# A change to a kernel

A Trainium2 kernel in raw Bass. Each change is traced through the code before it is run; then its result is given, and at the end why.

## The inputs

From the reference program:

~~~python
D_MODEL = 1024
BATCH = 1
SEQ = 512
DEPTH = 2
N_EVEN = (DEPTH + 1) // 2
N_ODD = DEPTH // 2
ALPHA = (2.0 * DEPTH) ** 0.25
BETA = (8.0 * DEPTH) ** -0.25
LN_EPS = 1e-5
NEG_INF = -1e30
D_S5 = D_MODEL // 2
S5_GROUP = 16
S5_GROUPS = D_S5 // S5_GROUP
S5_STATE = 64
DT_MIN = 0.001
DT_MAX = 0.1
D_CONV = D_MODEL // 2
CONV_WIDTH = 31
EVEN_IN = D_S5 + 2 * D_CONV
HEAD_DIM = 64
N_HEADS = D_MODEL // HEAD_DIM
N_KV_HEADS = 4
GQA = N_HEADS // N_KV_HEADS
CMP_LEN = 32
CMP_STRIDE = 16
SEL_LEN = 64
N_SELECT = 16
WINDOW = 512
Q_BLOCK = 64
FORCE_BONUS = 1e4
ROPE_THETA = 10000.0
Q_WIDTH = N_HEADS * HEAD_DIM
KV_WIDTH = N_KV_HEADS * HEAD_DIM
GATE_WIDTH = 3 * N_HEADS
ODD_IN = Q_WIDTH + 6 * KV_WIDTH + GATE_WIDTH
N_EXPERTS = 64
TOP_K = 8
D_EXPERT = D_MODEL // 4
D_SHARED = D_MODEL // 4
ROUTE_SCALE = 2.5
EXPERT_BLOCK = 128
kernel_name = "s5_conformer_nsa_moe_hybrid"
~~~

The reference program's inputs, by name, type and shape:

~~~text
x: float32 [1, 512, 1024]
ev_w_in: float32 [1, 1024, 1536]
ev_b_in: float32 [1, 1536]
s5_lam_re: float32 [1, 32, 64]
s5_lam_im: float32 [1, 32, 64]
s5_log_dt: float32 [1, 32]
s5_b_re: float32 [1, 32, 64, 16]
s5_b_im: float32 [1, 32, 64, 16]
s5_c_re: float32 [1, 32, 16, 64]
s5_c_im: float32 [1, 32, 16, 64]
s5_d: float32 [1, 32, 16]
s5_w_glu: float32 [1, 512, 512]
s5_b_glu: float32 [1, 512]
cv_w: float32 [1, 31, 512]
cv_b: float32 [1, 512]
cv_ln_g: float32 [1, 512]
cv_ln_b: float32 [1, 512]
ev_w_out: float32 [1, 1024, 1024]
od_w_in: float32 [1, 1024, 2608]
cmp_w_k: float32 [1, 32, 64, 64]
cmp_w_v: float32 [1, 32, 64, 64]
cmp_pe_k: float32 [1, 32, 64]
cmp_pe_v: float32 [1, 32, 64]
od_w_out: float32 [1, 1024, 1024]
ln1_g: float32 [2, 1024]
ln1_b: float32 [2, 1024]
ln2_g: float32 [2, 1024]
ln2_b: float32 [2, 1024]
router_w: float32 [2, 1024, 64]
router_b: float32 [2, 64]
ex_w_gate: float32 [2, 64, 1024, 256]
ex_w_up: float32 [2, 64, 1024, 256]
ex_w_down: float32 [2, 64, 256, 1024]
sh_w_gate: float32 [2, 1024, 256]
sh_w_up: float32 [2, 1024, 256]
sh_w_down: float32 [2, 256, 1024]
~~~

## The kernel

This version passes the check below. Parts that the changes do not touch are left out, as marked.

~~~python
from contextlib import ExitStack
import numpy as np
from concourse import mybir
from concourse.bass import IndirectOffsetOnAxis, ds
BF16 = mybir.dt.bfloat16
F32, F32R, U32, I32 = mybir.dt.float32, mybir.dt.float32r, mybir.dt.uint32, mybir.dt.int32
ALU, ACT, AX = mybir.AluOpType, mybir.ActivationFunctionType, mybir.AxisListType
class Names:
    pass
P = 128
SEQ, D, NT = 512, 1024, 4
KC = D // P
E, TOPK, DE = 64, 8, 256
HC = DE // P
ALPHA, EPS, ROUTE_SCALE = 4.0 ** 0.25, 1e-5, 2.5
HP = P // 2
STEPS, SLOTS = 3, 4
MIN_ROUNDS, MAX_ROUNDS = SEQ * TOPK // P // SLOTS, 31
# ... lines 19 to 21 left out
class Part:
    def __init__(self, nc, name):
        self.nc, self.name, self.stack, self.sems = nc, name, ExitStack(), []
    def __enter__(self):
        return self
    def __exit__(self, *exc):
        done = self.stack.__exit__(*exc)
        if exc[0] is None and self.sems:
            self.nc.clear_and_free_semaphores(self.sems)
            self.nc.all_engine_barrier()
        return done
    def sb(self, name, shape, dtype=F32):
        return self.stack.enter_context(self.nc.sbuf_tensor(f"{self.name}_{name}", shape, dtype))
    def ps(self, name, shape, dtype=F32):
        return self.stack.enter_context(self.nc.psum_tensor(f"{self.name}_{name}", shape, dtype))
    def sem(self, name):
        self.sems.append(self.nc.alloc_semaphore(f"{self.name}_{name}"))
        return self.sems[-1]
class Chain:
    def __init__(self, sem):
        self.sem, self.count = sem, 0
    def mark(self, instruction):
        instruction.then_inc(self.sem, 1)
        self.count += 1
        return self.count
    def link(self, engine, instruction):
        engine.wait_ge(self.sem, self.mark(instruction))
def emit_transposes(pe, x_sb, ident, banks, done, evacuated):
    for c in range(KC):
        if c >= 2:
            pe.wait_ge(evacuated[c % 2], c // 2)
        for i in range(NT):
            mm = pe.transpose(banks[c % 2][:, i * P:(i + 1) * P],
                              x_sb[:, i, :].rearrange("t (k c) -> t c k", c=KC)[:, c, :], ident)
        mm.then_inc(done, 1)
# ... lines 57 to 63 stand in the diff
        owner_id = s.sb("owner_id", [1, NBT], I32)
        last_round = s.sb("last_round", [E, 1], I32)
        per_slot = 2 * KC * DE + HC * D
        weights = s.sb("weights", [P, (SLOTS - 1) * per_slot])
        wide = g.wide[:].rearrange("p k d -> p (k d)")
        spaces = [weights[:, j * per_slot:(j + 1) * per_slot] for j in range(SLOTS - 1)] + [wide[:, 0:per_slot]]
# ... lines 70 to 88 left out
        scores, biased, rest, sel, gate, pos = [early[:, q * NT * E:(q + 1) * NT * E].rearrange("p (i e) -> p i e", i=NT) for q in range(6)]
        posT, selT, gateT = [early[0:E, 6 * NT * E + q * SEQ:6 * NT * E + (q + 1) * SEQ] for q in range(3)]
        flat_xgT = xgT[:].rearrange("p k t -> p (k t)")
        rw = flat_xgT[:, 0:KC * E].rearrange("p (c e) -> p c e", c=KC)
        gleft = flat_xgT[:, KC * E:KC * E + NT * NBT].rearrange("p (i b) -> p i b", i=NT)
        rb = s.sb("rb", [P, E])
        top = s.sb("top", [P, NT, 8])
# ... lines 96 to 103 left out
        large, small, spilt = s.sb("large", [E, NBT]), s.sb("small", [E, NBT]), s.sb("spilt", [E, NBT])
        owner, ownbase, below = s.sb("owner", [E, NBT]), s.sb("ownbase", [E, NBT]), s.sb("below", [E, NBT])
# ... lines 106 to 113 stand in the diff
        nchunk_ready, incl_done, owner_ready = s.sem("nchunk_ready"), s.sem("incl_done"), s.sem("owner_ready")
        ids_done, below_ready, rank_done = s.sem("ids_done"), s.sem("below_ready"), s.sem("rank_done")
# ... lines 116 to 131 left out
        half_done, folded, summed, stored = s.sem("half_done"), s.sem("folded"), s.sem("summed"), s.sem("stored")
        adds = Chain(s.sem("adds"))
        dve_steps = Chain(s.sem("dve_steps"))
        block = s.stack.enter_context(nc.Block())
        def load_gu(sp, e, j):
            for k, src in enumerate((w["ex_w_gate"], w["ex_w_up"])):
                sp.dma_start(wgu[j][:, k], src[layer, ds(e, 1)].rearrange("o (p c) f -> p (o c) f", c=KC)).then_inc(gu_landed[j], 16)
        def load_dn(sp, e, j):
            sp.dma_start(wdn[j][:, :, :], w["ex_w_down"][layer, ds(e, 1)].rearrange("o (p c) n -> p (o c) n", c=HC)).then_inc(dn_landed[j], 16)
        def rounds(eng):
            eng.wait_ge(owners, 2)
            last = eng.value_load(last_round[0:1, 0:1], min_val=MIN_ROUNDS - 1, max_val=MAX_ROUNDS - 1)
# ... lines 144 to 156 left out
            return k == STEPS - 1 and not (type(t) is int and t < 0)
        def later(t, k, n):
# ... lines 159 to 172 stand in the diff
                load_gu(sp, e, j)
                load_dn(sp, e, j)
# ... lines 175 to 217 left out
            if out is None:
                sp.wait_ge(summed, 1)
                g.load_wide(sp, w["od_w_in_heads"].rearrange("(p c) f -> p c f", c=KC)[:, :, 0:D])
            else:
                for i in range(NT):
                    norm.wait_tile(sp, i)
# ... lines 224 to 226 left out
        def _(pool):
# ... lines 228 to 261 left out
            for t, last in rounds(pool):
                for k in range(STEPS):
                    if not last:
                        gather_next(t, k)
# ... lines 266 to 280 stand in the diff
                for k in range(a, b):
                    mm = pe.matmul(bG[:, :], g.xT[:, k, i * P:(i + 1) * P], sgu[:, :, k, :],
                                   start=(k == 0), stop=(k == KC - 1))
                if b == KC:
                    mm.then_inc(sh_gu_done, 1)
# ... lines 286 to 354 left out
            def down(t, k):
# ... lines 356 to 366 left out
                for half in range(2):
                    cols = slice(half * 512, (half + 1) * 512)
                    for n in range(HC):
                        if not paired(t, k):
                            mm = pe.matmul(bY[half][:, :], hidT[:, n, :], wdn[j][:, n, cols], start=(n == 0), stop=(n == HC - 1))
                        else:
                            for h in range(2):
# ... lines 374 to 382 stand in the diff
                    pe.matmul(bS[:, i * E:(i + 1) * E], c["ones"], sel[:, j, :], start=False, stop=(j == i - 1))
# ... lines 384 to 394 stand in the diff
                pe.transpose(bX[0][0:E, i * P:(i + 1) * P], pos[:, i, :], c["ident"])
                mm = pe.transpose(bX[1][0:E, i * P:(i + 1) * P], gate[:, i, :], c["ident"])
            mm.then_inc(tt_done, 1)
# ... lines 398 to 404 stand in the diff
                pe.matmul(bX[0][:, i * NBT:(i + 1) * NBT], posT[:, i * P:(i + 1) * P], owner[:], start=True, stop=False)
                pe.matmul(bX[0][:, i * NBT:(i + 1) * NBT], c["negones"][0:E, :], ownbase[:], start=False, stop=True)
                mm = pe.matmul(bX[1][:, i * NBT:(i + 1) * NBT], gateT[:, i * P:(i + 1) * P], owner[:], start=True, stop=True)
            mm.then_inc(tab_done, 1)
            pe.wait_ge(below_ready, 1)
# ... lines 410 to 417 stand in the diff
            slot_list(-1, 2)
            shared_gate_up(2, 0, 4)
            slot_list(0, 0)
            shared_gate_up(2, 4, 8)
# ... lines 422 to 425 left out
            shared_gate_up(3, 0, 8)
# ... lines 427 to 449 left out
            for i in range(NT):
                if i >= 2:
                    pe.wait_ge(folded, i - 1)
                for r in range(ON_PE):
                    pe.wait_ge(landed[i][r // 2], 16)
                    for h in range(2):
                        mm = pe.matmul(bsum[i % 2][h][:, :], c["ident"], pieces[4 * i + r // 2][:, r % 2, h * 512:(h + 1) * 512],
                                       start=(r == 0), stop=(r == ON_PE - 1))
# ... lines 458 to 468 stand in the diff
                    act.wait_ge(sh_hid_ready, i)
                act.activation(sil[:], bG[:, 0:DE], ACT.Silu).then_inc(sh_silu_ready, 1)
            def shared_copy_hidden(i):
# ... lines 472 to 474 left out
                act.activation(hidT[:].rearrange("p c t -> p (c t)"), bH[:, 0:DE], ACT.Copy).then_inc(sh_hidT_ready, 1)
            def copy_rows(t, k):
                act.wait_ge(xT_done, step_no(t, k) + 1)
                act.activation(xgT[:, 0:4, :].rearrange("p k t -> p (k t)"), bX[0][:, :], ACT.Copy).then_inc(xT_a, 1)
# ... lines 479 to 484 left out
            def copy_hidden(t, k):
                act.wait_ge(hidT_done, step_no(t, k) + 1)
                act.activation(hidT[:].rearrange("p c t -> p (c t)"), bH[:, 0:DE], ACT.Copy).then_inc(hidT_ready, 1)
            def scale(t, k):
# ... lines 489 to 493 left out
                act.activation(y[k][:, 0:512], bY[0][:, :], ACT.Copy, scale=sgate[k][:, 0:1]).then_inc(y_a, 1)
            shared_silu(0)
            act.wait_ge(tab_done, 1)
            act.activation(entry[:, :, :, 6], bX[1][:, 0:NT * NBT].rearrange("p (i b) -> p i b", i=NT), ACT.Copy).then_inc(gate_hi, 1)
            act.wait_ge(rank_done, 1)
            act.activation(entry[:, :, :, 5], bL[:, 0:NT * NBT].rearrange("p (i b) -> p i b", i=NT), ACT.Copy).then_inc(tables, 1)
# ... lines 500 to 513 left out
            for t, last in rounds(act):
                for k in range(STEPS):
                    copy_hidden(t, k)
                    if not last or k + 1 < STEPS:
                        silu(*later(t, k, 1))
                    if not last or k + 2 < STEPS:
                        copy_rows(*later(t, k, 2))
                    scale(t, k)
            for i in range(NT):
# ... lines 523 to 531 stand in the diff
                    dve.wait_ge(sh_hidT_done, i)
                dve.tensor_tensor(hid[:], sil[:], bG[:, DE:2 * DE], ALU.mult).then_inc(sh_hid_ready, 1)
            def shared_sum(i):
# ... lines 535 to 537 left out
                for h in range(2):
                    cols = slice(h * 512, (h + 1) * 512)
                    last = dve.scalar_tensor_tensor(g.x[:, i, cols], g.x[:, i, cols], ALPHA, bY[h][:, :],
                                                    ALU.mult, ALU.add)
                last.then_inc(acc_ready, 1)
            def one_hot(t, k):
# ... lines 544 to 546 left out
                if not paired(t, k):
                    dve.tensor_tensor(hot[:], c["slotno"].unsqueeze(1).to_broadcast([P, NT, P]),
                                      posb[:, :, ds(slot(t, k), 1)].to_broadcast([P, NT, P]), ALU.is_equal).then_inc(hot_ready, 1)
                else:
                    for h in range(2):
                        last = dve.tensor_tensor(hot2[h][:, :, HP * h:HP * h + HP], c["slotno"][:, 0:HP].unsqueeze(1).to_broadcast([P, NT, HP]),
                                                 posb[:, :, ds(slot(t, k) + h, 1)].to_broadcast([P, NT, HP]), ALU.is_equal)
                    last.then_inc(hot_ready, 1)
            def take_list(t, k):
# ... lines 556 to 560 left out
                dve.tensor_scalar(free1[:], bL[:, 9:10], 1.0, c["negtrash"], ALU.subtract, ALU.mult).then_inc(listed_ready, 1)
                dve.wait_ge(listed_ready, b + 1)
                dve.tensor_tensor(idx[k][:], listed[k][:, 0:2], free1[:].to_broadcast([P, 2]), ALU.add).then_inc(idx_ready, 1)
# ... lines 564 to 570 left out
            def copy_rows(t, k):
                dve.wait_ge(xT_done, step_no(t, k) + 1)
                dve.tensor_copy(xgT[:, 4:8, :].rearrange("p k t -> p (k t)"), bX[1][:, :]).then_inc(xT_v, 1)
# ... lines 574 to 579 left out
            def scale(t, k):
# ... lines 581 to 584 left out
                    dve.wait_ge(scattered[k], 16 * uses(t, k))
                dve.tensor_scalar(y[k][:, 512:1024], bY[1][:, :], sgate[k][:, 0:1], None, ALU.mult).then_inc(y_v, 1)
# ... lines 587 to 601 stand in the diff
            dve.tensor_reduce(nchunk[:], over[:], AX.X, ALU.add).then_inc(nchunk_ready, 1)
            dve.tensor_tensor(pos.rearrange("p i e -> p (i e)"), bS[:, 0:NT * E],
                              sel.rearrange("p i e -> p (i e)"), ALU.mult).then_inc(pos_ready, 1)
            link(dve.tensor_tensor(gate, scores, sel, ALU.mult))
            link(dve.tensor_reduce(gsum[:], gate, AX.X, ALU.add))
            link(dve.reciprocal(ginv[:], gsum[:]))
            for i in range(NT):
                last = dve.tensor_scalar(gate[:, i, :], gate[:, i, :], ginv[:, i:i + 1], ROUTE_SCALE, ALU.mult, ALU.mult)
            last.then_inc(gate_ready, 1)
# ... lines 611 to 621 left out
            dve.wait_ge(dve_steps.sem, dve_steps.count - 1)
# ... lines 623 to 630 left out
            link(dve.tensor_tensor(small[:], small[:], spilt[:], ALU.add))
            dve.tensor_tensor(owner[:], large[:], small[:], ALU.add).then_inc(owner_ready, 1)
# ... lines 633 to 639 stand in the diff
            dve.wait_ge(tt_done, 1)
            dve.tensor_copy(posT, bX[0][0:E, :]).then_inc(tt_ready, 1)
            dve.tensor_copy(gateT, bX[1][0:E, :]).then_inc(tt_ready, 1)
            dve.tensor_scalar(selT, bX[0][0:E, :], 0.5, None, ALU.is_gt).then_inc(tt_ready, 1)
            dve.wait_ge(tab_done, 1)
            dve.tensor_copy(posb[:, :, 0:NBT], bX[0][:, 0:NT * NBT].rearrange("p (i b) -> p i b", i=NT)).then_inc(tables, 1)
            gates = bX[1][:, 0:NT * NBT].rearrange("p (i b) -> p i b", i=NT)
# ... lines 647 to 693 left out
            for i in range(NT):
                dve.wait_ge(half_done, i + 1)
                for h in range(2):
                    cols = slice(h * 512, (h + 1) * 512)
                    last = adds.mark(dve.tensor_tensor(g.x[:, i, cols], g.x[:, i, cols], bsum[i % 2][h][:, :], ALU.add))
                dve.wait_ge(adds.sem, last)
                dve.sem_inc(folded, 1)
                for r in range(ON_PE, TOPK):
                    if r < TOPK - 1:
                        adds.link(dve, add_row(i, r))
                    else:
                        add_row(i, r).then_inc(summed, 1)
                dve.wait_ge(summed, i + 1)
# ... lines 707 to 743 left out
def make_wide(nc, g):
    g.wide = nc.alloc_sbuf_tensor("wide", [P, KC, D], F32)
    g.wide_landed = nc.alloc_semaphore("wide_landed")
    loads = []
    def load_wide(sp, source):
        loads.append(source)
# ... lines 750 to 776 stand in the diff
    def dve_tile(self, dve, i):
        for h in range(2):
            last = self.steps.mark(dve.bn_stats(self.stats[:, i, h, :], self.g.x[:, i, h * 512:(h + 1) * 512]))
        dve.wait_ge(self.steps.sem, last)
        dve.bn_aggr(self.mv[:, i, :], self.stats[:, i, :, :]).then_inc(self.mv_ready, 1)
        dve.wait_ge(self.mv_ready, i + 1)
        dve.scalar_tensor_tensor(self.g.x[:, i, :], self.g.x[:, i, :], self.mv[:, i, 0:1], self.gamma[:],
# ... lines 784 to 846 stand in the diff
LC = P // GS
NCH = SEQ // LC
NPAIR = (TAPS + 1) // 2
# ... lines 850 to 854 left out
for _name, _n in (("b_in", 12), ("b_glu", 4), ("cv_b", 4), ("ln_g", 4), ("ln_b", 4), ("taps", CT * 2 * NPAIR),
# ... lines 856 to 858 left out
NCOLS = COLS["ident2"][1]
# ... lines 860 to 874 left out
def even_mixer(nc, g, w, yT):
    with Part(nc, "even") as outer:
        e = Names()
        cols = outer.sb("cols", [P, NCOLS])
        e.cols = cols
# ... lines 880 to 893 left out
def even_in_project(nc, g, w, e):
    with Part(nc, "evin") as s:
# ... lines 896 to 904 left out
        bank = [s.ps(f"bank{k}", [P, 512]) for k in range(8)]
        win_landed = [s.sem(f"win_landed{k}") for k in range(3)]
        cols_loaded, bc_loaded, cleared, bdiag_ready = s.sem("cols_loaded"), s.sem("bc_loaded"), s.sem("cleared"), s.sem("bdiag_ready")
        xt_done, xt_a, xt_v = s.sem("xt_done"), s.sem("xt_copied_act"), s.sem("xt_copied_dve")
        done, u_ready, u_stored, u_moved = s.sem("product_done"), s.sem("u_ready"), s.sem("u_stored"), s.sem("u_moved")
# ... lines 910 to 914 left out
        dve_steps = Chain(s.sem("dve_steps"))
        col = e.col
        block = s.stack.enter_context(nc.Block())
# ... lines 918 to 920 left out
        def _(sp):
# ... lines 922 to 924 left out
            sp.dma_start(e.cols[:], w["columns"]).then_inc(cols_loaded, 16)
# ... lines 926 to 941 left out
        def _(pool):
            pool.memset(e.bdiag[:], 0.0).then_inc(cleared, 1)
            for k in range(2):
                pool.memset(e.h2[k][:, :, 0:TAPS - 1], 0.0).then_inc(cleared, 1)
                pool.memset(e.h2[k][:, :, TAPS - 2 + SEQ], 0.0).then_inc(cleared, 1)
            pool.wait_ge(cleared, 5)
            pool.wait_ge(bc_loaded, 32)
            for q in range(2):
                for k in range(2):
                    pool.tensor_copy(e.bdiag[HP * q:HP * q + HP, :, k, GS * q:GS * q + GS], e.b[HP * q:HP * q + HP, k]).then_inc(bdiag_ready, 1)
# ... lines 952 to 1033 left out
        def _(dve):
# ... lines 1035 to 1126 left out
            for t in range(CT):
# ... lines 1128 to 1130 left out
                for k in range(2):
                    rows = slice(HP * k, HP * k + HP)
                    for a in range(2):
                        at = TAPS - 1 - a
                        last = dve.scalar_tensor_tensor(e.h2[k][HP * a:HP * a + HP, t, at:at + SEQ], bank[2 + n % 6][rows, :],
                                                        col["b_in"][rows, 4 + t:5 + t], sig[rows, t % 2, :], ALU.add, ALU.mult)
                last.then_inc(h_ready, 1)
def s5_and_conv(nc, g, e, yT):
    with Part(nc, "s5") as s:
# ... lines 1140 to 1148 left out
        dve_steps = Chain(s.sem("dve_steps"))
# ... lines 1150 to 1155 left out
        block = s.stack.enter_context(nc.Block())
# ... lines 1157 to 1159 left out
        def _(sp):
            sp.wait_ge(cleared, 1)
            for m in range(LC):
                at = GS * (LC - 1 - m)
                for q in range(2):
                    sp.dma_start(toep[GS * m:GS * m + GS].rearrange("p (j q) c -> p q j c", q=2)[:, q, :, at:P],
                                 e.kern[GS * q:GS * q + GS, :, 0:P - at]).then_inc(toep_ready, 16)
            for h in range(2):
                sp.wait_ge(y_copied, 2 * h + 2)
                for l in range(LC):
                    sp.dma_start(g.y_s5_dram[h * 2 * P:(h + 1) * 2 * P, l, :].rearrange("(g h) k -> h g k", h=GS),
                                 ysb[GS * l:GS * l + GS, G // 2 * h:G // 2 * (h + 1), :]).then_inc(y_stored[h], 16)
                sp.wait_ge(y_stored[h], 16 * LC)
                for t in range(2 * h, 2 * h + 2):
                    sp.dma_start(yT[:, t, :], g.y_s5_dram[t * P:(t + 1) * P].rearrange("c l k -> c (l k)")).then_inc(y_moved, 16)
            sp.wait_ge(y_moved, 64)
        @block.gpsimd
        def _(pool):
            pool.memset(toep[:], 0.0).then_inc(cleared, 1)
            pool.memset(state[:, :, :, 0], 0.0).then_inc(padded, 1)
# ... lines 1180 to 1224 left out
        def _(act):
            for b in range(4):
                h, q = b // 2, b % 2
                act.wait_ge(y_done, h + 1)
                act.activation(ysb[:, G // 2 * h:G // 2 * (h + 1), :].rearrange("p (j q) k -> p q j k", q=2)[:, q],
                               bY[b][:, :].rearrange("p (j k) -> p j k", k=NCH), ACT.Copy).then_inc(y_copied, 1)
                if b == 1:
                    act.wait_ge(conv_done, 1)
                    act.activation(yT[:, CT, :], conv_bank[0][:, :], ACT.Identity, bias=col["cv_b"][:, 0:1]).then_inc(conv_copied, 1)
            for t in range(1, CT):
                act.wait_ge(conv_done, t + 1)
                act.activation(yT[:, CT + t, :], conv_bank[t][:, :], ACT.Identity, bias=col["cv_b"][:, t:t + 1]).then_inc(conv_copied, 1)
        @block.vector
        def _(dve):
            link = lambda ins: dve_steps.link(dve, ins)
            mark = dve_steps.mark
            def diagonals(t):
                for k in range(2):
                    last = dve.tensor_tensor(diag[:, t, k], col["ident2"].unsqueeze(1).to_broadcast([P, NPAIR, HP]),
# ... lines 1244 to 1279 left out
        sq, std, rstd, eps = s.sb("sq", [P, CT, SEQ]), s.sb("std", [P, SEQ]), s.sb("rstd", [P, SEQ]), s.sb("eps", [P, 1])
        bank = [s.ps(f"bank{k}", [P, 512]) for k in range(4)]
# ... lines 1282 to 1284 left out
        mean_done, cen_ready, sq_ready, var_done, std_ready, rstd_ready, norm_ready = (
            s.sem("mean_done"), s.sem("cen_ready"), s.sem("sq_ready"), s.sem("var_done"), s.sem("std_ready"), s.sem("rstd_ready"), s.sem("norm_ready"))
        eps_ready = s.sem("eps_ready")
        col, uT = e.col, e.uT
        block = s.stack.enter_context(nc.Block())
        @block.sync
        def _(sp):
            sp.dma_start(wglu[:], w["s5_w_glu"][0].rearrange("(c p) f -> p c f", p=P)).then_inc(wglu_landed, 16)
            g.load_wide(sp, w["ev_w_out"][0].rearrange("(c p) n -> p c n", p=P))
        @block.tensor
        def _(pe):
            for k in range(CT):
                mm = pe.matmul(bM[:, :], g.c["ones"], yT[:, CT + k, :], start=(k == 0), stop=(k == CT - 1))
            mm.then_inc(mean_done, 1)
            pe.wait_ge(wglu_landed, 16)
            pe.wait_ge(gl_ready, CT)
            for f in range(CT):
                if f == 1:
                    pe.wait_ge(sq_ready, CT)
                    for k in range(CT):
                        mm = pe.matmul(bV[:, :], g.c["ones"], sq[:, k, :], start=(k == 0), stop=(k == CT - 1))
                    mm.then_inc(var_done, 1)
                for k in range(CT):
                    mm = pe.matmul(bank[f][:, :], wglu[:, k, f * P:(f + 1) * P], gl[:, k, :], start=(k == 0), stop=(k == CT - 1))
                mm.then_inc(glu_done, 1)
# ... lines 1310 to 1372 left out
def odd_in_project(nc, g, w, a):
    with Part(nc, "oddin") as s:
        win = s.sb("win", [P, KC, ODD_IN - KC_COL])
        raw, turned = s.sb("raw", [P, 2, SEQ]), s.sb("turned", [P, 2, 2, SEQ])
        bank = [s.ps(f"bank{k}", [P, 512]) for k in range(8)]
        landed = [s.sem(f"landed{k}") for k in range(2)]
        xt_done, xt_a, xt_v = s.sem("xt_done"), s.sem("xt_copied_act"), s.sem("xt_copied_dve")
        done, raw_ready, rot_done, turned_ready, roped = s.sem("product_done"), s.sem("raw_ready"), s.sem("rot_done"), s.sem("turned_ready"), s.sem("roped")
        v_done, v_ready, vc_ready = s.sem("v_done"), s.sem("v_ready"), s.sem("vc_ready")
        block = s.stack.enter_context(nc.Block())
# ... lines 1383 to 1387 left out
        def _(sp):
            src = w["od_w_in_heads"].rearrange("(p c) f -> p c f", c=KC)
            for k, (lo, hi) in enumerate(((KC_COL, KS_COL), (KS_COL, ODD_IN))):
                sp.dma_start(win[:, :, lo - KC_COL:hi - KC_COL], src[:, :, lo:hi]).then_inc(landed[k], 16)
            for k, name in enumerate(("cmp_w_k", "cmp_w_v")):
                for half in range(2):
                    sp.dma_start(a.cw[k][64 * half:64 * half + 64], w[name][0].rearrange("l d e -> d l e")).then_inc(a.cw_landed[k], 16)
            for k, name in enumerate(("kc", "vc")):
                sp.dma_start(a.kT[name][:, NP2, 0:CLEN], w["pe_columns"][:, k * CLEN:(k + 1) * CLEN]).then_inc(a.pe_landed, 16)
        @block.tensor
        def _(pe):
# ... lines 1399 to 1407 left out
            for n in range(NR):
                cols, _ = roped_tiles[n]
# ... lines 1410 to 1457 left out
        def _(dve):
            for k in range(1, KC, 2):
                dve.wait_ge(xt_done, k + 1)
                dve.tensor_copy(g.xT[:, k, :], bank[1][:, :]).then_inc(xt_v, 1)
            for n in range(NR):
                dve.wait_ge(raw_ready, n + 1)
                if n >= 2:
                    dve.wait_ge(roped, n - 1)
                dve.tensor_tensor(turned[:, n % 2, 0, :], raw[:, n % 2, :], g.c["cos"], ALU.mult)
                dve.wait_ge(rot_done, n + 1)
                dve.tensor_tensor(turned[:, n % 2, 1, :], bank[4 + n % 2][:, :], g.c["sin"], ALU.mult).then_inc(turned_ready, 1)
        @block.gpsimd
        def _(pool):
            for name in ("kc", "vc"):
                pool.memset(a.kT[name][:, NP2, CLEN:], 0.0)
            for n in range(NR):
                pool.wait_ge(turned_ready, n + 1)
                pool.tensor_tensor(roped_tiles[n][1], turned[:, n % 2, 0, :], turned[:, n % 2, 1, :], ALU.add).then_inc(roped, 1)
def compress(nc, g, w, a):
    with Part(nc, "cmp") as s:
        cw = a.cw
        shift = s.sb("shift", [P, 2])
        vT = s.sb("vT", [P, NP2, 2 * 32])
        bank = [s.ps(f"bank{k}", [P, 512]) for k in range(3)]
        done, shift_ready, ready, vt_done, v_ready = (
            s.sem("products_done"), s.sem("shift_ready"), s.sem("ready"), s.sem("vt_done"), s.sem("v_ready"))
        cleared = s.sem("cleared")
        block = s.stack.enter_context(nc.Block())
        @block.gpsimd
        def _(pool):
            pool.memset(vT[:], 0.0).then_inc(cleared, 1)
            pool.memset(a.kcmp[:, :, NCMP:], 0.0).then_inc(cleared, 1)
        @block.tensor
        def _(pe):
            for k in range(2):
                pe.wait_ge(a.cw_landed[k], 32)
            pe.wait_ge(a.pe_landed, 32)
            for n in range(CLEN):
                for k, name in enumerate(("kc", "vc")):
                    for half in range(2):
                        rows, outs = slice(64 * half, 64 * half + 64), slice(64 * (half ^ k), 64 * (half ^ k) + 64)
                        mm = pe.matmul(bank[k][outs, 0:(NP2 + 1) * NCMP], cw[k][rows, n, :],
                                       a.kT[name][rows, :, n:n + CSTRIDE * (NCMP - 1) + 1:CSTRIDE],
                                       start=(n == 0), stop=(n == CLEN - 1))
            mm.then_inc(done, 1)
            pe.wait_ge(ready, 3)
            for u in range(NP2):
                mm = pe.transpose(bank[2][0:64, u * P:(u + 1) * P], vT[:, u, :], g.c["ident"])
            mm.then_inc(vt_done, 1)
        @block.vector
        def _(dve):
            dve.wait_ge(done, 1)
            for k in range(2):
                dve.tensor_copy(shift[:, k:k + 1], bank[k][:, NP2 * NCMP:NP2 * NCMP + 1]).then_inc(shift_ready, 1)
            dve.wait_ge(shift_ready, 2)
            dve.wait_ge(cleared, 2)
            for k, rows, out in ((0, slice(0, P), a.kcmp[:, :, 0:NCMP]), (1, slice(64, P), vT[0:64, :, 0:NCMP]),
                                 (1, slice(0, 64), vT[64:P, :, 32:32 + NCMP])):
                dve.tensor_scalar(out, bank[k][rows, 0:NP2 * NCMP].rearrange("p (u n) -> p u n", u=NP2),
                                  shift[rows, k:k + 1], None, ALU.add).then_inc(ready, 1)
            dve.wait_ge(vt_done, 1)
            dve.tensor_copy(a.vcmp[:].rearrange("n u d -> n (u d)"), bank[2][0:64, 0:NP2 * P]).then_inc(v_ready, 1)
def attention(nc, g, w, a, yT):
    units = 8 * NT
    with Part(nc, "att") as s:
# ... lines 1523 to 1533 left out
        inv_ready, coef_ready, scaled = s.sem("inv_ready"), s.sem("coef_ready"), s.sem("scaled")
# ... lines 1535 to 1537 left out
        block = s.stack.enter_context(nc.Block())
# ... lines 1539 to 1561 left out
        def _(sp):
            g.load_wide(sp, w["od_w_out_heads"].rearrange("(c p) n -> p c n", p=P))
        @block.tensor
        def _(pe):
            def scores(n, out, key, done):
# ... lines 1567 to 1648 left out
        def _(act):
            copy = lambda out, in_: act.activation(out, in_, ACT.Copy)
            for k in range(units + 3):
                if k < units:
# ... lines 1653 to 1659 left out
                    for d in hosted(k):
                        act.wait_ge(c_shifted, d + 1)
                        flat = cp[d % 2][:].rearrange("p i h n -> p (i h n)")
                        act.activation(flat, flat, ACT.Exp, scale=-1.0).then_inc(c_exp, 1)
# ... lines 1664 to 1672 left out
                if k >= 6 and k % NT == 2:
# ... lines 1674 to 1676 left out
                    copy(yT[:, NU * pair + j, :], bO[d % 2][:, :]).then_inc(o_copied, 1)
        @block.vector
        def _(dve):
            def mask(n, hb):
                i, width = n % NT, (n % NT + 1) * P
                bank, half = (bSel, bWin)[hb // 2], hb % 2
                dve.tensor_tensor_reduce(prob[n % 3][:, hb, 0:width], bank[:, half, 0:width], g.c["causal"][:, (NT - 1 - i) * P:NT * P],
                                         1.0, 3e38, ALU.add, ALU.min, low[n % 2][:, hb:hb + 1]).then_inc(masked, 1)
# ... lines 1685 to 1707 left out
            def scale(n):
# ... lines 1709 to 1716 left out
                for hb in range(4):
                    dve.tensor_scalar(prob[n % 3][:, hb, 0:width], prob[n % 3][:, hb, 0:width], coef[n % 2][:, hb:hb + 1], None,
                                      ALU.mult).then_inc(scaled, 1)
# ... lines 1720 to 1742 left out
def program(nc, w, out, where):
    g = Names()
    g.h_dram = [nc.dram_tensor(f"h{layer}", (SEQ, D), F32, kind="Internal").ap() for layer in range(2)]
    g.y_dram = [nc.dram_tensor(f"y{layer}", (SEQ * TOPK, D), F32, kind="Internal").ap() for layer in range(2)]
    g.u_dram, g.y_s5_dram = (nc.dram_tensor(k, (DS5, LC, NCH), F32, kind="Internal").ap() for k in ("u_s5", "y_s5"))
    load_constants(nc, g, w["const_table"], where)
    g.x = nc.alloc_sbuf_tensor("x_sb", [P, NT, D], F32)
    g.xT = nc.alloc_sbuf_tensor("xT", [P, KC, SEQ], F32)
# ... lines 1751 to 1760 stand in the diff
def kernel(**inputs):
# ... lines 1762 to 1774 left out
~~~

## The check

Each version is built for the chip and then run in the instruction-level simulator with its race detector on. The run must end, and the outputs must be finite and agree with the reference within bounds. A version can fail by a data race, a semaphore race, a deadlock, NaN or inf, wrong values, a read of memory that it has not written, or a refusal by the build. The simulator fills memory that was never written with NaN and refuses most reads of bytes that still belong to an earlier tile.

## Change 1, to the kernel above

~~~diff
--- before.py
+++ after.py
@@ -57,7 +57,10 @@
 def moe_layer(nc, g, w, layer, out=None):
     with Part(nc, f"moe{layer}") as s:
         h_dram, y_dram = g.h_dram[layer], g.y_dram[layer]
-        norm = Norm(s, g, w["ln2_g"][layer], w["ln2_b"][layer], alone=True)
+        out_weights = g.wide_value()
+        scale_row, shift_row = s.sb("ln_g", [P, D]), s.sb("ln_b", [P, D])
+        norm1 = Norm(s, g, "ln1", w["ln1_g"][layer], w["ln1_b"][layer], scale_row, shift_row)
+        norm = Norm(s, g, "ln2", w["ln2_g"][layer], w["ln2_b"][layer], scale_row, shift_row)
         c = g.c
         posb = s.sb("posb", [P, NT, NBT + SLOTS])
         entry = s.sb("entry", [P, NT, NBT, NLIST], BF16)
@@ -106,8 +109,10 @@
         bank = [s.ps(f"bank{k}", [P, 512]) for k in range(8)]
         bX, bL, bG, bH, bY, bS = bank[0:2], bank[2], bank[3], bank[4], bank[5:7], bank[7]
         bsum = [bX, [bL, bS]]
+        bout = bank[3:7]
         ON_PE = 5
         loaded, shared_loaded, h_written = s.sem("router_loaded"), s.sem("shared_loaded"), s.sem("h_written")
+        out_done, added = s.sem("out_done"), s.sem("out_added")
         xt_done, xt_a, xt_v = s.sem("xt_done"), s.sem("xt_copied_act"), s.sem("xt_copied_dve")
         logits_done, scores_ready = s.sem("logits_done"), s.sem("scores_ready")
         sel_ready, gate_ready, pos_done, pos_ready = s.sem("sel_ready"), s.sem("gate_ready"), s.sem("pos_done"), s.sem("pos_ready")
@@ -159,14 +164,17 @@
             return t + (k + n) // STEPS, (k + n) % STEPS
         @block.sync
         def _(sp):
+            norm1.load(sp)
             sp.dma_start(rw, w["router_w"][layer].rearrange("(p c) e -> p c e", c=KC)).then_inc(loaded, 16)
             sp.dma_start(rb[:], w["router_b"][layer].partition_broadcast(P)).then_inc(loaded, 16)
             sp.dma_start(sgu[:, 0], w["sh_w_gate"][layer].rearrange("(p c) f -> p c f", c=KC)).then_inc(shared_loaded, 16)
             sp.dma_start(sgu[:, 1], w["sh_w_up"][layer].rearrange("(p c) f -> p c f", c=KC)).then_inc(shared_loaded, 16)
             sp.dma_start(sdn, w["sh_w_down"][layer].rearrange("(p c) n -> p c n", c=HC)).then_inc(shared_loaded, 16)
             for i in range(NT):
+                norm1.wait_tile(sp, i)
                 sp.dma_start(h_dram[i * P:(i + 1) * P, :], g.x[:, i, :]).then_inc(h_written, 16)
             norm.load(sp)
+            sp.wait_ge(out_done, 2 * NT)
             sp.wait_ge(owners, 2)
             for n, j in ((0, 3), (1, 0), (2, 1)):
                 e = sp.value_load(owner_id[0:1, n:n + 1], min_val=0, max_val=E - 1)
@@ -266,15 +274,31 @@
                     send(t, k)
         @block.tensor
         def _(pe):
-            emit_transposes(pe, g.x, c["ident"], bX, xt_done, (xt_a, xt_v))
-            pe.wait_ge(loaded, 32)
-            pe.wait_ge(xt_a, 4)
-            pe.wait_ge(xt_v, 4)
-            for i in range(NT):
+            def out_project(i, h):
+                n = 2 * i + h
+                if n >= 4:
+                    pe.wait_ge(added, n - 3)
                 for k in range(KC):
-                    mm = pe.matmul(bL[:, i * E:(i + 1) * E], g.xT[:, k, i * P:(i + 1) * P], rw[:, k, :],
+                    mm = pe.matmul(bout[n % 4][:, :], g.xT[:, k, i * P:(i + 1) * P], g.wide[:, k, h * 512:(h + 1) * 512],
                                    start=(k == 0), stop=(k == KC - 1))
-            mm.then_inc(logits_done, 1)
+                mm.then_inc(out_done, 1)
+            def x_transposes(i):
+                norm1.wait_tile(pe, i)
+                if i:
+                    pe.wait_ge(xt_a, i)
+                    pe.wait_ge(xt_v, i)
+                for n in range(KC):
+                    mm = pe.transpose(bX[n // 4][:, (n % 4) * P:(n % 4 + 1) * P],
+                                      g.x[:, i, :].rearrange("t (k c) -> t c k", c=KC)[:, n, :], c["ident"])
+                mm.then_inc(xt_done, 1)
+            def logits(i):
+                pe.wait_ge(loaded, 32)
+                pe.wait_ge(xt_a, i + 1)
+                pe.wait_ge(xt_v, i + 1)
+                for k in range(KC):
+                    mm = pe.matmul(bS[:, 0:E] if i == NT - 1 else bL[:, i * E:(i + 1) * E], g.xT[:, k, i * P:(i + 1) * P], rw[:, k, :],
+                                   start=(k == 0), stop=(k == KC - 1))
+                mm.then_inc(logits_done, 1)
             def shared_gate_up(i, a, b):
                 if a == 0 and i:
                     pe.wait_ge(sh_hid_ready, i)
@@ -374,9 +398,28 @@
                                 mm = pe.matmul(bY[half][HP * h:HP * h + HP, :], hidT[:, n, HP * h:HP * h + HP], wdn[2 + h][:, n, cols],
                                                start=(n == 0), stop=(n == HC - 1))
                 mm.then_inc(dn_done, 1)
+            pe.wait_ge(g.wide_landed, out_weights)
+            out_project(0, 0)
+            out_project(0, 1)
+            out_project(1, 0)
+            x_transposes(0)
+            out_project(1, 1)
+            logits(0)
+            out_project(2, 0)
+            x_transposes(1)
+            out_project(2, 1)
+            logits(1)
+            out_project(3, 0)
+            x_transposes(2)
+            out_project(3, 1)
+            logits(2)
             pe.wait_ge(shared_loaded, 48)
+            pe.wait_ge(added, 2 * NT - 3)
             shared_gate_up(0, 0, 4)
-            pe.wait_ge(sel_ready, 1)
+            x_transposes(3)
+            logits(3)
+            shared_gate_up(0, 4, 8)
+            pe.wait_ge(sel_ready, 2)
             for i in range(NT):
                 pe.matmul(bS[:, i * E:(i + 1) * E], c["upto"], sel[:, i, :], start=True, stop=(i == 0))
                 for j in range(i):
@@ -384,11 +427,11 @@
             for i in range(NT):
                 mm = pe.matmul(bS[0:E, 256:257], sel[:, i, :], c["ones"][:, 0:1], start=(i == 0), stop=(i == NT - 1))
             mm.then_inc(pos_done, 1)
-            shared_gate_up(0, 4, 6)
+            shared_gate_up(1, 0, 2)
             pe.wait_ge(nchunk_ready, 1)
             pe.matmul(bH[0:E, 260:262], c["upto"][0:E, 0:E], nchunk[:], start=True, stop=True)
             pe.matmul(bH[0:E, 264:266], c["ones"][0:E, 0:E], nchunk[:], start=True, stop=True).then_inc(incl_done, 1)
-            shared_gate_up(0, 6, 8)
+            shared_gate_up(1, 2, 4)
             pe.wait_ge(pos_ready, 1)
             pe.wait_ge(gate_ready, 1)
             for i in range(NT):
@@ -398,7 +441,7 @@
             pe.wait_ge(owner_ready, 1)
             pe.matmul(bS[0:1, 300:300 + NBT], c["rowno"][0:E, 0:1], owner[:], start=True, stop=True)
             pe.matmul(bS[0:E, 0:NBT], c["upto"][0:E, 0:E], owner[:], start=True, stop=True).then_inc(ids_done, 1)
-            shared_gate_up(1, 0, 4)
+            shared_gate_up(1, 4, 8)
             pe.wait_ge(owner_ready, 2)
             pe.wait_ge(tt_ready, 3)
             for i in range(NT):
@@ -410,8 +453,8 @@
             for i in range(NT):
                 mm = pe.matmul(bL[:, i * NBT:(i + 1) * NBT], selT[:, i * P:(i + 1) * P], below[:], start=True, stop=True)
             mm.then_inc(rank_done, 1)
-            shared_gate_up(1, 4, 8)
             shared_transposes(0)
+            pe.wait_ge(added, 2 * NT)
             shared_down(0)
             shared_transposes(1)
             pe.wait_ge(tables, TABLES)
@@ -458,11 +501,21 @@
                 mm.then_inc(half_done, 1)
         @block.scalar
         def _(act):
-            for k in range(0, KC, 2):
-                act.wait_ge(xt_done, k + 1)
-                act.activation(g.xT[:, k, :], bX[0][:, :], ACT.Copy).then_inc(xt_a, 1)
-            act.wait_ge(logits_done, 1)
-            act.activation(scores.rearrange("p i e -> p (i e)"), bL[:, 0:NT * E], ACT.Sigmoid).then_inc(scores_ready, 1)
+            def copy_x(i):
+                act.wait_ge(xt_done, i + 1)
+                act.activation(g.xT[:, 0:4, i * P:(i + 1) * P], bX[0][:, :].rearrange("p (k t) -> p k t", k=4), ACT.Copy).then_inc(xt_a, 1)
+            norm1.act_tile(act, 0)
+            copy_x(0)
+            norm1.act_tile(act, 1)
+            copy_x(1)
+            norm1.act_tile(act, 2)
+            copy_x(2)
+            norm1.act_tile(act, 3)
+            copy_x(3)
+            for a, b in ((0, NT - 1), (NT - 1, NT)):
+                act.wait_ge(logits_done, b)
+                made = bS[:, 0:E] if a else bL[:, 0:b * E]
+                act.activation(scores[:, a:b, :].rearrange("p i e -> p (i e)"), made, ACT.Sigmoid).then_inc(scores_ready, 1)
             def shared_silu(i):
                 act.wait_ge(sh_gu_done, i + 1)
                 if i:
@@ -523,9 +576,23 @@
                 norm.act_tile(act, i)
         @block.vector
         def _(dve):
-            for k in range(1, KC, 2):
-                dve.wait_ge(xt_done, k + 1)
-                dve.tensor_copy(g.xT[:, k, :], bX[1][:, :]).then_inc(xt_v, 1)
+            def add_out(i, h):
+                n, cols = 2 * i + h, slice(h * 512, (h + 1) * 512)
+                dve.wait_ge(out_done, n + 1)
+                dve.scalar_tensor_tensor(g.x[:, i, cols], g.x[:, i, cols], ALPHA, bout[n % 4][:, :],
+                                         ALU.mult, ALU.add).then_inc(added, 1)
+            def copy_x(i):
+                dve.wait_ge(xt_done, i + 1)
+                dve.tensor_copy(g.xT[:, 4:8, i * P:(i + 1) * P], bX[1][:, :].rearrange("p (k t) -> p k t", k=4)).then_inc(xt_v, 1)
+            norm1.dve_begin(dve)
+            for i in range(NT):
+                add_out(i, 0)
+                if i:
+                    copy_x(i - 1)
+                add_out(i, 1)
+                dve.wait_ge(added, 2 * i + 2)
+                norm1.dve_tile(dve, i)
+            copy_x(NT - 1)
             def shared_hidden(i):
                 dve.wait_ge(sh_silu_ready, i + 1)
                 if i:
@@ -587,15 +654,18 @@
             link = lambda ins: dve_steps.link(dve, ins)
             mark = dve_steps.mark
             dve.wait_ge(loaded, 32)
-            dve.wait_ge(scores_ready, 1)
-            link(dve.tensor_tensor(biased, scores, rb[:].unsqueeze(1).to_broadcast([P, NT, E]), ALU.add))
-            for i in range(NT):
-                last = mark(dve.max(top[:, i, :], biased[:, i, :]))
-            dve.wait_ge(dve_steps.sem, last)
-            for i in range(NT):
-                last = mark(dve.match_replace(rest[:, i, :], top[:, i, :], biased[:, i, :], -3e38))
-            dve.wait_ge(dve_steps.sem, last)
-            dve.tensor_tensor(sel, rest, biased, ALU.not_equal).then_inc(sel_ready, 1)
+            for a, b in ((0, NT - 1), (NT - 1, NT)):
+                dve.wait_ge(scores_ready, 1 if a == 0 else 2)
+                link(dve.tensor_tensor(biased[:, a:b, :], scores[:, a:b, :], rb[:].unsqueeze(1).to_broadcast([P, b - a, E]), ALU.add))
+                for i in range(a, b):
+                    last = mark(dve.max(top[:, i, :], biased[:, i, :]))
+                dve.wait_ge(dve_steps.sem, last)
+                for i in range(a, b):
+                    last = mark(dve.match_replace(rest[:, i, :], top[:, i, :], biased[:, i, :], -3e38))
+                dve.wait_ge(dve_steps.sem, last)
+                dve.tensor_tensor(sel[:, a:b, :], rest[:, a:b, :], biased[:, a:b, :], ALU.not_equal).then_inc(sel_ready, 1)
+            shared_hidden(0)
+            dve.wait_ge(sel_ready, 2)
             dve.wait_ge(pos_done, 1)
             link(dve.tensor_copy(cnt[:], bS[0:E, 256:257]))
             link(dve.tensor_scalar(over[:].rearrange("e v k -> e (v k)"), c["thresholds"][0:E, :], cnt[:, 0:1], None, ALU.is_lt))
@@ -633,7 +703,6 @@
             link(dve.tensor_scalar(ownbase[:], c["aslot"][0:E, :], excl[:, 0:1], float(P), ALU.subtract, ALU.mult))
             link(dve.tensor_tensor(ownbase[:], ownbase[:], large[:], ALU.mult))
             dve.scalar_tensor_tensor(ownbase[:], small[:], small_base[:, 0:1], ownbase[:], ALU.mult, ALU.add).then_inc(owner_ready, 1)
-            shared_hidden(0)
             dve.wait_ge(ids_done, 1)
             dve.tensor_copy(owner_id[0:1, :], bS[0:1, 300:300 + NBT]).then_inc(owners, 1)
             dve.tensor_copy(below[:], bS[0:E, 0:NBT]).then_inc(below_ready, 1)
@@ -750,27 +819,24 @@
         sp.dma_start(g.wide[:], source).then_inc(g.wide_landed, 16)
     def wait_wide(pe):
         pe.wait_ge(g.wide_landed, 16 * len(loads))
-    g.load_wide, g.wait_wide = load_wide, wait_wide
+    def wide_value():
+        return 16 * len(loads)
+    g.load_wide, g.wait_wide, g.wide_value = load_wide, wait_wide, wide_value
 class Norm:
-    def __init__(self, s, g, gamma, beta, alone=False):
-        self.g, self.alone = g, alone
-        self.gamma, self.beta = s.sb("ln_g", [P, D]), s.sb("ln_b", [P, D])
+    def __init__(self, s, g, tag, gamma, beta, scale, shift):
+        self.g, self.gamma, self.beta = g, scale, shift
         self.gamma_dram, self.beta_dram = gamma, beta
-        self.stats, self.mv = s.sb("ln_stats", [P, NT, 2, 6]), s.sb("ln_mv", [P, NT, 2])
-        self.std, self.rstd, self.eps = s.sb("ln_std", [P, NT]), s.sb("ln_rstd", [P, NT]), s.sb("ln_eps", [P, 1])
-        self.loaded, self.eps_ready = s.sem("ln_loaded"), s.sem("ln_eps_ready")
-        self.mv_ready, self.std_ready, self.rstd_ready = s.sem("ln_mv_ready"), s.sem("ln_std_ready"), s.sem("ln_rstd_ready")
-        self.centred, self.scaled = s.sem("ln_centred"), s.sem("ln_scaled")
-        self.done, self.last_done = s.sem("ln_done"), s.sem("ln_last_done")
-        self.steps = Chain(s.sem("ln_dve_steps"))
+        self.stats, self.mv = s.sb(f"{tag}_stats", [P, NT, 2, 6]), s.sb(f"{tag}_mv", [P, NT, 2])
+        self.std, self.rstd, self.eps = s.sb(f"{tag}_std", [P, NT]), s.sb(f"{tag}_rstd", [P, NT]), s.sb(f"{tag}_eps", [P, 1])
+        self.loaded, self.eps_ready = s.sem(f"{tag}_loaded"), s.sem(f"{tag}_eps_ready")
+        self.mv_ready, self.std_ready, self.rstd_ready = s.sem(f"{tag}_mv_ready"), s.sem(f"{tag}_std_ready"), s.sem(f"{tag}_rstd_ready")
+        self.centred, self.done = s.sem(f"{tag}_centred"), s.sem(f"{tag}_done")
+        self.steps = Chain(s.sem(f"{tag}_dve_steps"))
     def load(self, sp):
         sp.dma_start(self.gamma[:], self.gamma_dram.partition_broadcast(P)).then_inc(self.loaded, 16)
         sp.dma_start(self.beta[:], self.beta_dram.partition_broadcast(P)).then_inc(self.loaded, 16)
     def wait_tile(self, engine, i):
-        if i < NT - 1:
-            engine.wait_ge(self.done, i + 1)
-        else:
-            engine.wait_ge(self.last_done, 1)
+        engine.wait_ge(self.done, i + 1)
     def dve_begin(self, dve):
         dve.memset(self.eps[:], EPS).then_inc(self.eps_ready, 1)
         dve.wait_ge(self.loaded, 32)
@@ -784,63 +850,14 @@
                                  ALU.subtract, ALU.mult).then_inc(self.centred, 1)
         dve.wait_ge(self.std_ready, i + 1)
         dve.reciprocal(self.rstd[:, i:i + 1], self.std[:, i:i + 1]).then_inc(self.rstd_ready, 1)
-        if self.alone or i == NT - 1:
-            dve.wait_ge(self.centred, i + 1)
-            dve.wait_ge(self.rstd_ready, i + 1)
-            dve.scalar_tensor_tensor(self.g.x[:, i, :], self.g.x[:, i, :], self.rstd[:, i:i + 1], self.beta[:],
-                                     ALU.mult, ALU.add).then_inc(self.done if i < NT - 1 else self.last_done, 1)
+        dve.wait_ge(self.centred, i + 1)
+        dve.wait_ge(self.rstd_ready, i + 1)
+        dve.scalar_tensor_tensor(self.g.x[:, i, :], self.g.x[:, i, :], self.rstd[:, i:i + 1], self.beta[:],
+                                 ALU.mult, ALU.add).then_inc(self.done, 1)
     def act_tile(self, act, i):
         act.wait_ge(self.eps_ready, 1)
         act.wait_ge(self.mv_ready, i + 1)
         act.activation(self.std[:, i:i + 1], self.mv[:, i, 1:2], ACT.Sqrt, bias=self.eps[:, 0:1]).then_inc(self.std_ready, 1)
-        if i < NT - 1 and not self.alone:
-            act.wait_ge(self.centred, i + 1)
-            act.wait_ge(self.rstd_ready, i + 1)
-            act.activation(self.g.x[:, i, :], self.g.x[:, i, :], ACT.Copy, scale=self.rstd[:, i:i + 1]).then_inc(self.scaled, 1)
-    def pool_tile(self, pool, i):
-        if i < NT - 1:
-            pool.wait_ge(self.loaded, 32)
-            pool.wait_ge(self.scaled, i + 1)
-            pool.tensor_tensor(self.g.x[:, i, :], self.g.x[:, i, :], self.beta[:], ALU.add).then_inc(self.done, 1)
-def out_project_norm(nc, name, g, yT, gamma, beta):
-    with Part(nc, name) as s:
-        norm = Norm(s, g, gamma, beta)
-        bank = [s.ps(f"bank{k}", [P, 512]) for k in range(4)]
-        done, summed = s.sem("product_done"), s.sem("summed")
-        block = s.stack.enter_context(nc.Block())
-        @block.sync
-        def _(sp):
-            norm.load(sp)
-        @block.tensor
-        def _(pe):
-            g.wait_wide(pe)
-            for n in range(2 * NT):
-                i, h = n // 2, n % 2
-                if n >= 4:
-                    pe.wait_ge(summed, n - 3)
-                for k in range(KC):
-                    mm = pe.matmul(bank[n % 4][:, :], yT[:, k, i * P:(i + 1) * P], g.wide[:, k, h * 512:(h + 1) * 512],
-                                   start=(k == 0), stop=(k == KC - 1))
-                mm.then_inc(done, 1)
-        @block.vector
-        def _(dve):
-            norm.dve_begin(dve)
-            for i in range(NT):
-                for h in range(2):
-                    n, cols = 2 * i + h, slice(h * 512, (h + 1) * 512)
-                    dve.wait_ge(done, n + 1)
-                    dve.scalar_tensor_tensor(g.x[:, i, cols], g.x[:, i, cols], ALPHA, bank[n % 4][:, :],
-                                             ALU.mult, ALU.add).then_inc(summed, 1)
-                dve.wait_ge(summed, 2 * i + 2)
-                norm.dve_tile(dve, i)
-        @block.scalar
-        def _(act):
-            for i in range(NT):
-                norm.act_tile(act, i)
-        @block.gpsimd
-        def _(pool):
-            for i in range(NT):
-                norm.pool_tile(pool, i)
 DS5, G, GS, NS = 512, 32, 16, 64
 TAPS, CT = 31, 4
 NJ = G * NS // P
@@ -1751,10 +1768,8 @@
     make_wide(nc, g)
     g.ident_loaded, g.consts_loaded, g.x_loaded = (nc.alloc_semaphore(k) for k in ("ident_loaded", "consts_loaded", "x_loaded"))
     even_mixer(nc, g, w, g.xT)
-    out_project_norm(nc, "out0", g, g.xT, w["ln1_g"][0], w["ln1_b"][0])
     moe_layer(nc, g, w, 0)
     odd_mixer(nc, g, w, g.xT)
-    out_project_norm(nc, "out1", g, g.xT, w["ln1_g"][1], w["ln1_b"][1])
     moe_layer(nc, g, w, 1, out[0])
 AS_THEY_ARE = ["x", "ev_w_in", "s5_w_glu", "ev_w_out", "cmp_w_k", "cmp_w_v", "ln1_g", "ln1_b", "ln2_g", "ln2_b", "router_w",
                "router_b", "ex_w_gate", "ex_w_up", "ex_w_down", "sh_w_gate", "sh_w_up", "sh_w_down"]
~~~

### Trace

1. Hunks in diff order, no judgement.
 - `moe_layer` head: `out_weights = g.wide_value()`, rows `ln_g`, `ln_b` shared by `norm1` and `norm`.
 - Banks and semaphores: `bout = bank[3:7]`, new `out_done`, `added`.
 - sync: `norm1.load`, `norm1.wait_tile` before each `h_dram` store, a wait on `out_done` 8.
 - PE: `out_project`, `x_transposes`, `logits` replace `emit_transposes` and the logits loop. The fourth logits tile goes to `bS[:, 0:E]`. The pieces of `shared_gate_up` move.
 - ACT: `copy_x`, `norm1.act_tile`, two Sigmoids.
 - DVE: `add_out`, `copy_x`, `norm1.dve_tile`, selection in ranges (0,3) and (3,4), `shared_hidden(0)` earlier.
 - `Norm`: tags, one `done`, no ACT or Pool tail. `out_project_norm` and its two calls go.

2. Does PE wait for the right weights in `g.wide`? `wide_value` returns `16 * len(loads)` when `moe_layer` starts. For layer 0, only the GLU part has called `load_wide`, so the value is 16. The layer's sync body appends the `od_w_in_heads` load later, yet `out_weights` was fixed before it. For layer 1 the loads are `ev_w_out`, `od_w_in_heads` and `od_w_out_heads`: 48. The multiples match the full DMA count that the Trainium skill's DMA page demands before data counts as landed.

3. Is `g.wide` overwritten while read? `spaces` puts slot 3 in `wide[:, 0:per_slot]`, 6144 of 8192 columns. Its first printed load follows `sp.wait_ge(out_done, 2 * NT)`, value 8, incremented by the eighth project group. Any alias of the other 2048 columns would be in lines 70 to 88, which are left out.

4. PSUM rotation of `bout`. n=0..3 write banks 3..6 with no wait. n=4 waits `added` 1, so bank 3 has been read; n=5 waits 2; n=7 waits 4, so bank 6 has been read. Next user of bank 3 is `shared_gate_up(0, 0, 4)`, after `added` 5, and the fifth add is n=4, the last reader of bank 3. DVE may then read banks 4 to 6 while PE writes 3. Bank 4 (`bH`) is next written after `x_transposes(3)`, whose `done` 4 follows `added` 8. `bY` is behind an explicit `added` 8.

5. Can `copy_x` overwrite `g.xT` that a projection still reads? Tile 0: PE issues project (0,0), (0,1), (1,0), then `x_transposes(0)`. The tensor page says matmuls complete in program order, so `xt_done` 1 implies both tile-0 projections are finished. `copy_x(0)` writes columns 0:128; project (1,1), possibly running, reads 128:256. Tile 3: `x_transposes(3)` comes after project (3,1). The columns stay disjoint.

6. `bX` reuse. `x_transposes(1)` waits `xt_a` 1 and `xt_v` 1; index 3 waits 3 and 3. ACT reads `bX[0]` and DVE `bX[1]`, two separate banks. The later transposes of `pos` and `gate` follow `logits(3)`, which waited 4 and 4. For n=5 the data goes to `bX[1]` columns 128:256 and is copied to `xT[:, 5, ...]`, the same chunk mapping as before.

7. Do the three queues block each other? PE reaches `x_transposes(0)` needing `done` 1. DVE gives it after adds n=0,1 and the norm, with ACT at `act_tile(0)`. DVE then takes add n=2 (already issued), `copy_x(0)` (`xt_done` 1), add n=3, which PE projects right after the transposes. Middle trip: project n=4 needs `added` 1, `x_transposes(1)` needs `done` 2, project n=5 needs `added` 2, and DVE's i=2 trip needs `out_done` 5, `xt_done` 2, `out_done` 6 in that order. Last: PE passes project n=7, `logits(2)`, gate half, then `x_transposes(3)` on `done` 4; DVE goes to `copy_x(3)` only after publishing 4. ACT's `act_tile(i)`, `copy_x(i)` alternation follows the same order. `shared_loaded` was issued by sync before its first norm wait. No cycle.

8. In-place norm on DVE: the vector page warns that the drain does not protect a same-engine read after write. `add_out` is followed by `dve.wait_ge(added, 2 * i + 2)` before `bn_stats`. The final scale waits `centred` i+1 and `rstd_ready` i+1. Each dependent pair is covered by a semaphore.

9. Shared rows: `norm.load` overwrites `ln_g` and `ln_b`. It is issued after the loop has waited `norm1.done` 4. That last instruction reads beta, and waited for `centred` 4, the last gamma read. The second norm has its own `loaded`. Every h store is also behind its own tile's `done`, so no raw sum is stored.

10. Split logits. `bL` holds three groups opened one after another, each finished before the next start. By the PSUM page a start clears bits in the bank, not data, so finished values survive. ACT reads `bL[:, 0:192]` after `logits_done` 3; the fourth group goes to bank 7, so no collision. It reads `bS[:, 0:64]` after 4. PE rewrites `bS` only after `sel_ready` 2, behind `scores_ready` 2.

11. Selection loop: trip one waits `scores_ready` 1 and handles [P,3,64], trip two waits 2 and handles [P,1,64]. `max`, `match_replace` and `not_equal` each have a wait on the chain between them. `sel` is read by `pos` and `gate` after `sel_ready` 2. ACT's second Sigmoid writes columns 192:256 while DVE reads 0:192 of `scores`.

12. Does moving `shared_hidden(0)` stall anything? `shared_gate_up(1, 0, 2)` waits `sh_hid_ready` 1. DVE makes that before `pos_done`, needing `sh_silu_ready` 1. ACT gives it after the two Sigmoids, and PE has raised `sh_gu_done` 1 in `shared_gate_up(0, 4, 8)` before waiting for `sel_ready` 2. The bank-3 group left open across `bS` and `bH` matmuls is in a different bank, so its bits are safe. Group 1 ends at k=7 before the table matmuls, each k once: 0-2, 2-4, 4-8.

13. Removed blocks: the old part ended with a barrier between projection and MoE. The printed new readers of `g.x` and `g.xT` have waits in its place. `pool_tile` and `last_done` have no printed user left. Waits in left-out Pool lines, and the `g.x` guard near line 535, cannot be read. Shared rows were already in this part; growth is one set of small stats, about 260 bytes, and eight more semaphores net, so no space sum is needed. PSUM stays at eight banks.

14. Legality: `scalar_tensor_tensor` in `add_out` has one PSUM input and writes SBUF; ACT and DVE copies have matching [P,4,128] views in fp32. `shared_hidden` and `link` are defined before use.

15. Nothing printed fails. The riskiest new access is the in-place reuse of `g.xT` by `copy_x` behind running projections, closed by `mm.then_inc(xt_done, 1)` after both projections of that tile in PE order. The remaining risk is an unseen alias of the tail of `wide` or an unseen stale count. The forecast is that the version passes.

Verdict before the run: it passes the check (chance of passing: 80 in 100).

### Result

The version passed the check. It also gave the right result on a Trainium2 chip.

## Why change 1 passed

A near version failed with a data race:

~~~text
PsumBankConflict: PSUM bank conflict (core 0): PE WRITE(moe0_bank2) and the earlier Activation READ(moe0_bank2) both use PSUM bank 2, partitions 0-31, and nothing orders them: the earlier instruction is Activation instruction #64 and engine PE is only synchronized with Activation instructions through #63.
Prior Instruction I-2829 : ACT Activation wait:S[moe0_logits_done]>=3 out=[dt.float32@moe0_xy_set+3072:[[6144, 128], [1, 192]]] in=[dt.float32@moe0_bank2_set:[[512, 128], [1, 192]], 0, 1, 0] func=ActivationFunctionType.Sigmoid  update:S[moe0_scores_ready]++1
[cut]
~~~

From that version to this one:

~~~diff
--- before.py
+++ after.py
@@ -297,5 +297,5 @@
                 pe.wait_ge(xt_v, i + 1)
                 for k in range(KC):
-                    mm = pe.matmul(bL[:, i * E:(i + 1) * E], g.xT[:, k, i * P:(i + 1) * P], rw[:, k, :],
+                    mm = pe.matmul(bS[:, 0:E] if i == NT - 1 else bL[:, i * E:(i + 1) * E], g.xT[:, k, i * P:(i + 1) * P], rw[:, k, :],
                                    start=(k == 0), stop=(k == KC - 1))
                 mm.then_inc(logits_done, 1)
@@ -515,5 +515,6 @@
             for a, b in ((0, NT - 1), (NT - 1, NT)):
                 act.wait_ge(logits_done, b)
-                act.activation(scores[:, a:b, :].rearrange("p i e -> p (i e)"), bL[:, a * E:b * E], ACT.Sigmoid).then_inc(scores_ready, 1)
+                made = bS[:, 0:E] if a else bL[:, 0:b * E]
+                act.activation(scores[:, a:b, :].rearrange("p i e -> p (i e)"), made, ACT.Sigmoid).then_inc(scores_ready, 1)
             def shared_silu(i):
                 act.wait_ge(sh_gu_done, i + 1)
~~~

The easiest place to break is the split Sigmoid. ACT issues `copy_x(3)` and then a Sigmoid that starts at `logits_done` 3. PE's `logits(3)` waits only for `loaded`, `xt_a` 4 and `xt_v` 4. Nothing orders its matmuls against that Sigmoid, so the two can overlap.

In the near version both used `bL`, bank 2. The Sigmoid read columns 0:192 and `logits(3)` wrote 192:256. The message names Activation #64, waiting for `logits_done` 3, and says PE is synchronized only through #63. That is likely `copy_x(3)`, whose `xt_a` PE had waited for. The PE writer is cut from the message and is likely a matmul of `logits(3)`.

The deciding rule is in the message and in the Trainium skill's PSUM page: the conflict is by bank and quadrant, and disjoint columns do not help. By that page an overlap on the chip raises an error and spoils the read; the near version on a chip is not run.

Here `bS[:, 0:E] if i == NT - 1 else bL[:, i * E:(i + 1) * E]` moves the fourth tile to bank 7. Its Sigmoid waits for `logits_done` 4. PE writes `bS` again only after `sel_ready` 2, which DVE raises after `scores_ready` 2. PE writes bank 2 again only later, behind that same wait.

The trace in hindsight. The forecast was right. Step 10 decided it: the first Sigmoid reads `bL[:, 0:192]` after 3, the fourth group goes to bank 7, and `bS` is rewritten behind `sel_ready` 2. Of these the near version lacked only the move of the fourth group to bank 7; its first Sigmoid already read columns 0:192 after 3. The counts hold: weights values 16 and 48, `added` 5 freeing bank 3, 260 bytes of new stats, eight semaphores net.

Step 15 ranked the `g.xT` reuse as riskiest, while the near run points at bank 2, which step 10 had already closed. Steps 3 and 13 left open an alias of the tail of `wide`, Pool lines and the `g.x` guard near `shared_sum`, all in left-out code. The passing check shows no fault there in the simulator, and the chip run gave the right result.

To carry over. When a PSUM reader is split so that it starts after only some of the groups, check which bank the remaining groups write: disjoint columns of one bank and quadrant still conflict unless something orders the writer after that read.
